# A change to a kernel

A Trainium2 kernel in raw Bass. Each change is traced through the code before it is run; then its result is given, and at the end why.

## The inputs

From the reference program:

~~~python
D_MODEL = 1024
BATCH = 1
SEQ = 256
DEPTH = 1
D_MIX = D_MODEL
D_A = D_MIX // 2
D_B = D_MIX - D_A
HEAD_CH = 64
N_HEADS_A = D_A // HEAD_CH
N_HEADS_B = D_B // HEAD_CH
CONV_A_WIDTH = 3
CONV_B_WIDTH = 31
D_IN = 3 * D_A + 2 * D_B
N_GROUPS = 4
EXPERTS_PER_GROUP = 8
N_EXPERTS = N_GROUPS * EXPERTS_PER_GROUP
TOP_K_IN_GROUP = 2
D_EXPERT = D_MODEL // 2
EPS = 1e-6
DEPTH_2 = 2
CHUNK = 64
HEAD_DIM = 64
H_A = 8
LEFT_CHUNKS = 8
REL_MAX = 256
H_B = 4
H_C = 8
H_IDX = 4
D_IDX = 64
TOPK_MAX = 256
H_X = 4
MEM_LEN = 256
D_FF = -(-8 * D_MODEL // (3 * 256)) * 256
QB = 128
ROPE_THETA = 10000.0
W_A = H_A * HEAD_DIM
W_B = H_B * 2 * HEAD_DIM
W_C = H_C * HEAD_DIM
IN_SPLITS = (W_A, W_A, W_A, W_B, W_B, W_B, W_C, W_C, W_C, H_IDX * D_IDX, D_IDX, H_IDX, 3 * D_MODEL)
N_IN = 3 * W_A + 3 * W_B + 3 * W_C + H_IDX * D_IDX + D_IDX + H_IDX + 3 * D_MODEL
REL_TABLE = CHUNK + REL_MAX
_drawn_inputs = setup_inputs
def setup_inputs(seed=0):
    out = dict(first_inputs(seed))
    for name, value in second_inputs(seed + 1).items():
        if name != "x":
            out[name + "_2"] = value
    return out
def setup_inputs(seed=0):
    import zlib
    import numpy as np
    out = dict(_drawn_inputs(seed))
    spreads = {}
    factors = {'b_route_group': 8.0, 'b_route_expert': 3.048, 'norm_cross_2': 6.014, 'mem_norm_2': 4.153}
    for name, (base, spread) in spreads.items():
        noise = np.random.default_rng([zlib.crc32(name.encode()), seed]).standard_normal(out[name].shape)
        drawn = base * np.exp(spread * noise) if base else spread * noise
        out[name] = __import__('jax').numpy.asarray(drawn.astype(out[name].dtype))
    for name, factor in factors.items():
        out[name] = (out[name] * factor).astype(out[name].dtype)
    return out
~~~

## The kernel

This version passes the check below. Parts that the changes do not touch are left out, as marked.

~~~python
from contextlib import ExitStack
import numpy as np
# ... lines 3 to 8 stand in the diff
AX = mybir.AxisListType
P = 128
SEQ = 256
D = 1024
KD = D // P
TT = SEQ // P
HALF = 512
# ... lines 16 to 21 left out
N_EXPERTS = N_GROUPS * PER_GROUP
# ... lines 23 to 33 left out
SCALE = float(CH) ** -0.5
NEG = -1.0e30
# ... lines 36 to 41 stand in the diff
CONST = {}
_at = 0
# ... lines 44 to 65 left out
MIX_PIECES = [("w_in", c) for c in (3, 4, 0, 2, 1)] + [("w_out", 0), ("w_out", 1)]
Q_A, K_A, V_A, Q_B, K_B, V_B, Q_C, K_C, V_C = (("in", 512 * i, 512) for i in range(9))
IDX = ("in", 4608, 324)
GATES = [("in", 4932 + 512 * i, 512) for i in range(6)]
DOWN = [(0, 3), (3, 6), (6, 9), (9, 12), (12, 15), (15, 18), (18, 22)]
LAYER_PIECES = ([Q_A, K_A, V_A, Q_B, K_B, V_B, IDX] + GATES[:2] + [Q_C, K_C, V_C] + GATES[2:]
# ... lines 72 to 78 stand in the diff
LAST = ["n_last", "out0", "out1"]
# ... lines 80 to 96 left out
WORK = ([("norm", "mix"), ("lam",), ("proj", 0, "qa"), ("proj", 1, "ka"), ("proj_v", 2, "va"),
# ... lines 98 to 101 left out
        + [("index", 0), ("index", 1), ("proj", 9, "qc"), ("proj", 10, "kc"), ("rope", 3, "qc"),
           ("proj_v", 11, "vc"), ("rope", 4, "kc")]
        + attention(8, 24, gate_parts((9, 13, 17, 21), 12, 2))
        + [("subln",)] + [("up", 16 + b, b) for b in range(3)]
# ... lines 106 to 111 stand in the diff
        kind = w[0]
        if kind == "norm":
            names.append(f"l_{w[1]}")
        elif kind in ("proj", "proj_v"):
# ... lines 116 to 146 left out
        assert name not in at, name
# ... lines 148 to 155 left out
def build(nc, x, mem, cst, vec1, vec2, relpad, w_in, w_out, w1, w3, w2, w_in_2, w_up_a, w_up_b, w_up_c,
# ... lines 157 to 165 left out
    with ExitStack() as ctx:
        def sb(name, shape, dt=F32):
            return ctx.enter_context(nc.sbuf_tensor(name, shape, dt))
# ... lines 169 to 175 stand in the diff
        consts = sb("consts", [P, N_CONST])
        memT = sb("memT", [P, KD, SEQ])
        std = sb("std", [P, SEQ])
# ... lines 179 to 186 left out
        win = sb("win", [P, 8, SEQ])
# ... lines 188 to 203 left out
        def g2(name):
            a, b = VEC2[name]
            return v2[:, a:b]
        ident = c("ident")
        def view(t, at, *dims):
            n = int(np.prod(dims))
            ap = t[:, at:at + n]
            if len(dims) == 2:
                return ap.rearrange("p (a b) -> p a b", a=dims[0])
            if len(dims) == 3:
                return ap.rearrange("p (a b c) -> p a b c", a=dims[0], b=dims[1])
            return ap
# ... lines 216 to 222 left out
        yT = view(big, 0, KD, SEQ)
# ... lines 224 to 233 left out
        gates = view(big, 0, 24, SEQ)
# ... lines 235 to 246 left out
        used = [0]
# ... lines 248 to 269 left out
        ring_full = [sem(f"ring_full{i}") for i in range(RING)]
# ... lines 271 to 276 stand in the diff
         credit_moe, sel_ready, gathered, xs_ready, w1_done, w3_done, silu1_ready, hid_ready, hidT_done, hidT_ready,
# ... lines 278 to 284 stand in the diff
            "credit_moe sel_ready gathered xs_ready w1_done w3_done silu1_ready hid_ready hidT_done hidT_ready "
# ... lines 286 to 292 stand in the diff
            d, n = seats[name]
            eng.wait_ge(duo_free[d], l * layer_tenancies[d] + n + 1)
        def freed(eng, name, l=0):
            d, n = seats[name]
            eng.wait_ge(duo_free[d], l * layer_tenancies[d] + n + 2)
        def free_of(name):
# ... lines 299 to 314 stand in the diff
                linked[0] += 1
                ins.then_inc(chain, 1)
                eng.wait_ge(chain, index * per + linked[0])
# ... lines 318 to 334 left out
        def _(sp):
            sp.dma_start(consts[:], cst).then_inc(consts_in, 16)
            sp.dma_start(mtok, mem.rearrange("b (t p) d -> p (b t) d", p=P)).then_inc(mem_in, 16)
# ... lines 338 to 341 left out
            for i, (name, col) in enumerate(MIX_PIECES):
# ... lines 343 to 345 left out
                sp.dma_start(view(ring[:, i % RING, :], 0, KD, HALF),
                             src[:, :, col * HALF:(col + 1) * HALF]).then_inc(ring_full[i % RING], 16)
            def load_pair(q, n):
                for at, done, src, k in ((0, w1_done, w1_v, KD), (2, w3_done, w3_v, KD), (4, w2_done, w2_v, 4)):
                    sp.wait_ge(done, n + 1)
# ... lines 351 to 357 left out
            sp.wait_ge(passes_ready, 1)
# ... lines 359 to 364 left out
            sp.wait_ge(w2_done, n_pass * PAIRS + 1)
            sp.sem_inc(held, 1)
            with sp.Fori(0, LAYERS) as l:
                sp.wait_ge(h_ready, l * 3 + 4)
# ... lines 369 to 379 stand in the diff
                    if kind == "in":
                        _, at, n = piece
                        dst, src = view(slot, 0, KD, n), rows(w_in_2, KD)[:, :, at:at + n]
                    elif kind == "up":
                        w = (w_up_a, w_up_b, w_up_c)[piece[1]]
                        dst, src = view(slot, 0, 4, D), rows(w, 4)
                    elif kind == "out":
                        a = piece[1] * HALF
                        dst, src = view(slot, 0, KD, HALF), rows(w_out_2, KD)[:, :, a:a + HALF]
                    elif kind == "q_x":
                        dst, src = view(slot, 0, KD, SEQ), rows(w_q_x, KD)
                    elif kind == "kv_x":
                        dst, src = view(slot, 0, KD, HALF), rows(w_kv_x, KD)
                    elif kind == "o_x":
                        dst, src = view(slot, 0, 2, D), rows(w_o_x, 2)
                    elif kind == "gu":
# ... lines 396 to 407 stand in the diff
        @block.tensor
        def _(pe):
            mm = pe.matmul
            def transpose_tokens(names, src):
                for half, name in enumerate(names):
                    enter(pe, name)
                    to = view(duo(name), 0, 4, SEQ)
# ... lines 415 to 419 left out
            def sums(name, mean, source, chunks, l=0):
                enter(pe, name, l)
# ... lines 422 to 437 stand in the diff
            pe.wait_ge(x_in, 16)
# ... lines 439 to 441 left out
            pe.wait_ge(sq_ready, 2)
# ... lines 443 to 449 stand in the diff
            sums("ln_var", c("mean_mixb"), sq, 4)
            pe.wait_ge(sq_ready, 4)
            for half in range(2):
                name = f"heads{half}"
                enter(pe, name)
                for k in range(4):
                    last = mm(view(duo(name), 0, 4, SEQ)[:, k, :], c("mean_head"), sq[:, half * 4 + k, :],
                              start=True, stop=True)
# ... lines 458 to 464 stand in the diff
            enter(pe, "tok0")
            enter(pe, "tok1")
            for half in range(2):
                to = duo(f"tok{half}")
# ... lines 469 to 491 left out
            with pe.Fori(0, n_pass) as p:
                with pe.Fori(0, PAIRS) as q:
# ... lines 494 to 531 left out
                    for half, d in enumerate((0, 3)):
                        for k in range(4):
                            kk = half * 4 + k
                            last = mm(view(psum[:, d, :], 0, 4, SEQ)[:, k, :], ysb[:, kk * P:(kk + 1) * P], selwT,
                                      start=True, stop=True)
                        last.then_inc(scat_done, 1)
# ... lines 538 to 543 stand in the diff
                    kind = w[0]
                    if kind == "norm":
                        at = {"mix": 0, "cross": 2, "ffn": 3}[w[1]]
# ... lines 547 to 570 stand in the diff
                                mm(to[:, o * SEQ:(o + 1) * SEQ], wx[:, k, o * P:(o + 1) * P], hT[:, k, :],
                                   start=(k == 0), stop=(k == KD - 1))
                        for half in range(2):
                            for k in range(KD):
                                mm(to[half * 64:half * 64 + 64, 512:512 + SEQ], wx[:, k, 256:320], hT[:, k, :],
                                   start=(k == 0), stop=(k == KD - 1))
                        for t in range(TT):
# ... lines 578 to 584 stand in the diff
                        enter(pe, f"r_{name}", l)
                        to = view(duo(f"r_{name}"), 0, 4, SEQ)
# ... lines 587 to 589 left out
                    elif kind == "index":
# ... lines 591 to 595 left out
                        for h in range(4):
                            cc, r = h // 2, h % 2
                            rows = slice(64 * r, 64 * r + 64)
                            last = mm(duo(name)[:, r * 512 + cc * SEQ:r * 512 + cc * SEQ + nk],
# ... lines 600 to 615 stand in the diff
                        if u == 0:
# ... lines 617 to 660 left out
                    elif kind == "subln":
                        pe.wait_ge(sq_ready, l * 4 + 6 + 2)
                        enter(pe, "subln", l)
                        for k in range(4):
                            last = mm(view(duo("subln"), 0, 4, SEQ)[:, k, :], c("mean_sub"), sq[:, k, :],
# ... lines 666 to 680 stand in the diff
                            for o in range(4):
                                oo = half * 4 + o
# ... lines 683 to 700 stand in the diff
                                mm(to[:, o, :], wk[:, k, o * P:(o + 1) * P], memT[:, k, :],
                                   start=(k == 0), stop=(k == KD - 1))
                        for t in range(TT):
# ... lines 704 to 715 stand in the diff
                            for o in range(4):
                                oo = half * 4 + o
# ... lines 718 to 733 stand in the diff
                                    last = mm(view(duo(f"dn_{oo // 4}"), 0, 4, SEQ)[:, oo % 4, :],
# ... lines 735 to 741 stand in the diff
            for t in range(TT):
                enter(pe, f"out{t}")
# ... lines 744 to 747 left out
        def _(act_e):
# ... lines 749 to 751 left out
            def copy(out_ap, in_ap):
                return nca.activation(out_ap, in_ap, ACT.Copy)
            def root(name, sums_no, l=0, per=0):
                act_e.wait_ge(sums_done, l * per + sums_no)
                return f(std[:], duo(name)[:, 0:SEQ], ACT.Sqrt, bias=eps[:])
            for d in range(DUOS):
                act_e.sem_inc(duo_free[d], 1)
            for half in range(2):
                act_e.wait_ge(turned, half + 1)
                copy(hT[:, half * 4:half * 4 + 4, :], view(duo(f"mem{half}"), 0, 4, SEQ)).then_inc(free_of(f"mem{half}"), 1)
# ... lines 762 to 800 left out
            for t in range(TT):
                act_e.wait_ge(turned, 5 + t)
                copy(htok[:, t, :], duo(f"tok{t}")).then_inc(free_of(f"tok{t}"), 1)
# ... lines 804 to 809 left out
            with act_e.Fori(0, n_pass) as p:
                with act_e.Fori(0, PAIRS) as q:
                    n = p * PAIRS + q
                    act_e.wait_ge(gathered, n + 1)
                    copy(xs, view(psum[:, 0, :], 0, KD, P)).then_inc(xs_ready, 1)
                    copy(selwT, psum[:, 3, 0:SEQ]).then_inc(xs_ready, 1)
# ... lines 816 to 818 left out
                    copy(hidT, view(psum[:, 3, 512:1024], 0, 4, P)).then_inc(hidT_ready, 1)
                    act_e.wait_ge(w2_done, n + 2)
                    copy(ysb, psum[:, 2, :]).then_inc(ysb_ready, 1)
            act_e.wait_ge(scat_added, n_pass * (2 * PAIRS) + 2)
            f(sq[:], xT[:], ACT.Square).then_inc(sq_ready, 1)
# ... lines 824 to 832 stand in the diff
                        elif w[1] == "cross":
# ... lines 834 to 838 left out
                        f(sq[:], xT[:], ACT.Square).then_inc(sq_ready, 1)
# ... lines 840 to 862 stand in the diff
                    elif kind == "scores":
                        u = w[1]
                        _, _, _, nk, _, _ = unit_aps(u)
# ... lines 866 to 870 left out
                    elif kind == "turn":
                        u = w[1]
                        ukind, _, _, nk, _, _ = unit_aps(u)
                        n = nk * (1 if ukind == "B" else 2)
                        act_e.wait_ge(probsT_done, l * N_UNITS + u + 1)
                        copy(probsT[:, u % 2, 0:n], duo(f"u_{u}")[:, 0:n]).then_inc(probsT_ready, 1)
# ... lines 877 to 890 left out
                    elif kind == "subln":
                        freed(act_e, "u_15", l)
                        act_e.wait_ge(rope_ready, l * 5 + 5)
                        f(sq[:, 0:4], outs[:, 1], ACT.Square).then_inc(sq_ready, 1)
# ... lines 895 to 909 stand in the diff
            act_e.wait_ge(x_ready, LAYERS + 1)
            f(sq[:], xT[:], ACT.Square).then_inc(sq_ready, 1)
            root("n_last", 8 + 4 * LAYERS + 1).then_inc(std_ready, 1)
            for t in range(TT):
                act_e.wait_ge(turned, 7 + t)
                copy(otok[:, t, :], duo(f"out{t}")).then_inc(otok_ready, 1)
        @block.vector
        def _(v):
# ... lines 918 to 930 stand in the diff
            v.memset(ub, 0.0).then_inc(pad_ready, 1)
# ... lines 932 to 1053 left out
            v.sem_inc(scat_added, 2)
            slots = c("iota").unsqueeze(1).unsqueeze(1).broadcast_to([P, TT, 2, SLOTS])
            with v.Fori(0, n_pass) as p:
                with v.Fori(0, PAIRS) as q:
# ... lines 1058 to 1064 left out
                    for half, d in enumerate((0, 3)):
                        v.wait_ge(scat_done, n * 2 + half + 1)
                        part = xT[:, half * 4:half * 4 + 4, :]
                        v.tensor_tensor(part, part, view(psum[:, d, :], 0, 4, SEQ), ALU.add).then_inc(scat_added, 1)
                v.tensor_scalar(rank, rank, -float(SLOTS), None, ALU.add).then_inc(shifted, 1)
                v.wait_ge(shifted, p + 1)
            v.wait_ge(scat_added, n_pass * (2 * PAIRS) + 2)
            norm("n_final", 7, xT, g1("norm_final"), xT)
            v.wait_ge(h_ready, 4)
# ... lines 1074 to 1085 stand in the diff
                        link(v.tensor_tensor(dots, lv[:, :, 0, :], lv[:, :, 1, :], ALU.mult))
                        v.tensor_reduce(lam[:, 0:2], dots, AX.X, ALU.add).then_inc(lam_dot, 1)
# ... lines 1088 to 1092 left out
                    elif kind == "rope":
# ... lines 1094 to 1101 left out
                        v.tensor_tensor(heads[name][:, 0:k], heads[name][:, 0:k], sq[:, 0:k], ALU.add
# ... lines 1103 to 1109 stand in the diff
                    elif kind == "scores":
                        u = w[1]
                        ukind, cc, qt, nk, _, _ = unit_aps(u)
# ... lines 1113 to 1144 left out
                    elif kind == "index":
# ... lines 1146 to 1148 left out
                        v.sem_inc(free_of(f"i_{t}"), 1)
# ... lines 1150 to 1154 left out
                        for _ in range(TOPK // 8):
                            v.sem_inc(held, 1)
                            link(v.max(top8[:], sc))
                            v.sem_inc(held, 1)
# ... lines 1159 to 1161 left out
                    elif kind == "subln":
                        v.wait_ge(std_ready, l * 4 + 7 + 2)
                        v.sem_inc(free_of("subln"), 1)
                        link(v.reciprocal(sq[:, 4:8], sq[:, 4:8]))
                        v.scalar_tensor_tensor(outs[:, 1], outs[:, 1], lam[:, 3:4], sq[:, 4:8], ALU.mult, ALU.mult
# ... lines 1167 to 1173 stand in the diff
                            name = f"up_{b}_{half}"
                            y = hT[:, half * 4:half * 4 + 4, :]
# ... lines 1176 to 1180 left out
                            if b:
                                ins = v.tensor_tensor(y, y, term, ALU.add)
                                if b == 2 and half == 1:
                                    ins.then_inc(mixed_ready, 1)
# ... lines 1185 to 1191 stand in the diff
                            v.tensor_tensor(part, part, view(duo(name), 0, 4, SEQ), ALU.add).then_inc(free_of(name), 1)
                    elif kind == "gate_up":
                        i = w[2]
                        v.wait_ge(silu_ready, l * (KF // 2) + i + 1)
# ... lines 1196 to 1202 stand in the diff
                        v.tensor_tensor(xT[:, 4:8], xT[:, 4:8], view(duo("dn_1"), 0, 4, SEQ), ALU.add).then_inc(x_ready, 1)
                        v.wait_ge(x_ready, l + 2)
                        v.sem_inc(free_of("dn_1"), 1)
# ... lines 1206 to 1209 left out
        def _(pool):
            pool.wait_ge(consts_in, 32)
            with pool.Fori(0, LAYERS) as l:
                for w in WORK:
# ... lines 1214 to 1220 left out
                    elif kind == "gates" and w[3] == 3:
                        g = w[2]
                        freed(pool, f"g_{g}", l)
                        pool.sem_inc(held, 1)
# ... lines 1225 to 1236 left out
    for to in range(P):
# ... lines 1238 to 1278 left out
        layers.append(np.concatenate([parts2[n] for n in VEC2], 1))
# ... lines 1280 to 1291 left out
~~~

## The check

Each version is built for the chip and then run in the instruction-level simulator with its race detector on. The run must end, and the outputs must be finite and agree with the reference within bounds. A version can fail by a data race, a semaphore race, a deadlock, NaN or inf, wrong values, a read of memory that it has not written, or a refusal by the build. The simulator fills memory that was never written with NaN and refuses most reads of bytes that still belong to an earlier tile.

## Change 1, to the kernel above

~~~diff
--- before.py
+++ after.py
@@ -3,6 +3,7 @@
 import concourse.bass as bass
 from concourse import mybir
 F32 = mybir.dt.float32
+F32R = mybir.dt.float32r
 I32 = mybir.dt.int32
 ALU = mybir.AluOpType
 ACT = mybir.ActivationFunctionType
@@ -36,6 +37,8 @@
 LAYER_LINKS = 124
 TAKEN = -3.0e38
 RING = 6
+RAW = 3
+PARTS = 4
 PIECE = 4096
 DUOS = 4
 DUO = 1024
@@ -72,7 +75,13 @@
                 + [("up", b) for b in range(3)] + [("out", 0), ("out", 1), ("q_x",), ("kv_x",), ("o_x",)]
                 + [("gu", i) for i in range(KF // 2)] + [("down", i) for i in range(len(DOWN))])
 N_MIX, N_LAYER = len(MIX_PIECES), len(LAYER_PIECES)
-assert N_LAYER % RING == 0
+assert N_LAYER % RAW == 0
+def is_split(piece):
+    return piece[0] == "gu" or (piece[0] == "in" and piece[2] == HALF)
+SPLIT_THROUGH = [4 * sum(is_split(p) for p in LAYER_PIECES[:i + 1]) for i in range(N_LAYER)]
+DIRECT_THROUGH = [sum(not is_split(p) for p in LAYER_PIECES[:i + 1]) for i in range(N_LAYER)]
+N_CHUNKS, N_DIRECT = SPLIT_THROUGH[-1], DIRECT_THROUGH[-1]
+LOADS = [2 if p[0] == "gu" else 1 for p in LAYER_PIECES]
 EARLY = (["mem0", "mem1", "x0", "x1", "n_mem", "n_mix"] + [f"win{i}" for i in range(5)]
          + ["ln_mean", "ln_var", "heads0", "heads1", "wout0", "wout1", "n_ffn", "tok0", "tok1", "logits", "rank"])
 LATE = ["n_final"]
@@ -106,6 +115,23 @@
         + [("out", 19, 0), ("out", 20, 1), ("norm", "cross"), ("cross_q", 21), ("cross_kv", 22)]
         + attention(24, 28, {}) + [("cross_o", 23), ("norm", "ffn")]
         + [("gate_up", 24 + i, i) for i in range(KF // 2)] + [("down",)])
+def with_splits(work):
+    out, split, used = [], 0, 0
+    piece_of = [i for i, p in enumerate(LAYER_PIECES) if is_split(p) for _ in range(4)]
+    direct_left = [i for i, p in enumerate(LAYER_PIECES) if not is_split(p)]
+    for w in work:
+        used += {"proj": 4, "proj_v": 4, "gate_up": 4, "gates": 1}.get(w[0], 0)
+        while (split < N_CHUNKS and split < used + PARTS - 1
+               and not (direct_left and direct_left[0] <= piece_of[split] - RAW)):
+            out.append(("split", split))
+            split += 1
+        assert split >= used
+        out.append(w)
+        if direct_left and w[0] in ("index_proj", "up", "out", "cross_q", "cross_kv", "cross_o"):
+            assert direct_left.pop(0) == w[1]
+    assert split == used == N_CHUNKS
+    return out
+WORK_SPLIT = with_splits(WORK)
 def tenants(work):
     names = []
     for w in work:
@@ -169,7 +195,13 @@
         def sem(name):
             return ctx.enter_context(nc.semaphore(name))
         psum = ctx.enter_context(nc.psum_tensor("psum", [P, DUOS, DUO], F32))
-        ring = sb("ring", [P, RING, PIECE])
+        with ExitStack() as first_block:
+            ring = first_block.enter_context(nc.sbuf_tensor("ring", [P, RING, PIECE], F32))
+        raw = sb("raw", [P, RAW, PIECE])
+        w_hi = sb("w_hi", [P, PARTS, KD * P], F32R)
+        w_lo = sb("w_lo", [P, PARTS, KD * P], F32R)
+        h_hi = sb("h_hi", [P, KD, SEQ], F32R)
+        h_lo = sb("h_lo", [P, KD, SEQ], F32R)
         xT = sb("xT", [P, KD, SEQ])
         hT = sb("hT", [P, KD, SEQ])
         sq = sb("sq", [P, KD, SEQ])
@@ -271,6 +303,7 @@
         moe_full = [sem(f"moe_full{i}") for i in range(RING)]
         duo_free = [sem(f"duo_free{i}") for i in range(DUOS)]
         piece_done = sem("piece_done")
+        raw_full = [sem(f"raw_full{i}") for i in range(RAW)]
         (consts_in, mem_in, x_in, vec2_in, turned, sq_ready, sums_done, std_ready, h_ready, x_ready,
          dve_chain, act_chain, pad_ready, conv_a_ready, gate_b_ready, ub_ready, yb_raw, centred, silu_b, y_ready,
          logits_done, gexp_ready, gneg_ready, d12_ready, e12_ready, member_ready, ranks_done, passes_ready,
@@ -278,7 +311,7 @@
          w2_done, ysb_ready, scat_done, scat_added, moe_chain,
          lam_dot, lam_exp, rot_done, cos_ready, rope_ready, idx_raw, idx_done, relu_ready, selneg_ready,
          scores_done, rowmax_ready, exp_ready, probs_ready, probsT_done, probsT_ready, attn_done, subln_ready,
-         gates_ready, held, conv_ready, shifted, kx_ready, mixed_ready, silu_ready, layer_chain, last_chain, otok_ready, out_done) = (sem(n) for n in (
+         direct_done, chunk_used, w_hi_ready, w_lo_ready, h_half, h_hi_ready, h_lo_ready, gates_ready, held, conv_ready, shifted, kx_ready, mixed_ready, silu_ready, layer_chain, last_chain, otok_ready, out_done) = (sem(n) for n in (
             "consts_in mem_in x_in vec2_in turned sq_ready sums_done std_ready h_ready x_ready "
             "dve_chain act_chain pad_ready conv_a_ready gate_b_ready ub_ready yb_raw centred silu_b y_ready "
             "logits_done gexp_ready gneg_ready d12_ready e12_ready member_ready ranks_done passes_ready "
@@ -286,7 +319,7 @@
             "w2_done ysb_ready scat_done scat_added moe_chain "
             "lam_dot lam_exp rot_done cos_ready rope_ready idx_raw idx_done relu_ready selneg_ready "
             "scores_done rowmax_ready exp_ready probs_ready probsT_done probsT_ready attn_done subln_ready "
-            "gates_ready held conv_ready shifted kx_ready mixed_ready silu_ready layer_chain last_chain otok_ready out_done").split())
+            "direct_done chunk_used w_hi_ready w_lo_ready h_half h_hi_ready h_lo_ready gates_ready held conv_ready shifted kx_ready mixed_ready silu_ready layer_chain last_chain otok_ready out_done").split())
         def duo(name):
             return psum[:, seats[name][0], :]
         def enter(eng, name, l=0):
@@ -299,16 +332,41 @@
             return duo_free[seats[name][0]]
         def slot_of(i):
             return ring[:, i % RING, :]
-        def done_piece(eng, i, l=0):
-            eng.wait_ge(piece_done, l * N_LAYER + i + 1)
-        def loads_by(i):
-            pieces = MIX_PIECES + LAYER_PIECES
-            n = [2 if piece[0] == "gu" else 1 for piece in pieces]
-            return (sum(n[j] for j in range(i % RING, i + 1, RING)),
-                    sum(n[j] for j in range(N_MIX, len(pieces)) if j % RING == i % RING))
-        def arrived(eng, i, l=0):
-            slot_loads, layer_loads = loads_by(i)
-            eng.wait_ge(ring_full[i % RING], (l * layer_loads + slot_loads) * 16)
+        def done_piece(eng, i):
+            eng.wait_ge(piece_done, i + 1)
+        def arrived(eng, i):
+            eng.wait_ge(ring_full[i % RING], (i // RING + 1) * 16)
+        def raw_of(i):
+            return raw[:, i % RAW, :]
+        def raw_arrived(eng, i, l):
+            so_far = sum(LOADS[j] for j in range(i % RAW, i + 1, RAW))
+            a_layer = sum(LOADS[j] for j in range(i % RAW, N_LAYER, RAW))
+            eng.wait_ge(raw_full[i % RAW], (l * a_layer + so_far) * 16)
+        def product_done(eng, i, l):
+            if is_split(LAYER_PIECES[i]):
+                eng.wait_ge(chunk_used, l * N_CHUNKS + SPLIT_THROUGH[i] + PARTS)
+            else:
+                eng.wait_ge(direct_done, l * N_DIRECT + DIRECT_THROUGH[i] + RAW)
+        def raw_free(eng, i, l):
+            before, back = (i - RAW, 0) if i >= RAW else (i - RAW + N_LAYER, 1)
+            if is_split(LAYER_PIECES[before]):
+                assert not back
+                eng.wait_ge(w_lo_ready, l * N_CHUNKS + SPLIT_THROUGH[before])
+            else:
+                eng.wait_ge(direct_done, l * N_DIRECT + DIRECT_THROUGH[before] + RAW - back * N_DIRECT)
+        def chunk_source(n):
+            i = next(j for j in range(N_LAYER) if SPLIT_THROUGH[j] > n)
+            return i, n - (SPLIT_THROUGH[i] - 4)
+        def chunk_raw(n):
+            i, o = chunk_source(n)
+            whole = view(raw_of(i), 0, KD, HALF)
+            return whole[:, 2 * o:2 * o + 2, :] if is_values(i) else whole[:, :, o * P:(o + 1) * P]
+        def is_values(i):
+            return LAYER_PIECES[i] in (V_A, V_B, V_C)
+        def chunk_part(parts, n):
+            i, _ = chunk_source(n)
+            dims = (2, HALF) if is_values(i) else (KD, P)
+            return view(parts[:, n % PARTS, :], 0, *dims)
         def linker(eng, chain, per=0, index=0):
             linked = [0]
             def link(ins):
@@ -369,11 +427,9 @@
                 sp.dma_start(v2[:], vec2[bass.ds(l, 1)].rearrange("a p n -> (a p) n")).then_inc(vec2_in, 16)
                 window = bass.AP(relpad.tensor, l * (8 * REL_ROW), [[1, P], [REL_ROW, 8], [1, SEQ]])
                 sp.dma_start(win[:], window).then_inc(vec2_in, 16)
-                first = N_MIX
-                for i, piece in enumerate(LAYER_PIECES):
-                    j = first + i
-                    sp.wait_ge(piece_done, l * N_LAYER + j - RING + 1)
-                    slot = ring[:, j % RING, :]
+                for j, piece in enumerate(LAYER_PIECES):
+                    raw_free(sp, j, l)
+                    slot = raw_of(j)
                     kind = piece[0]
                     def rows(w, k):
                         return w[bass.ds(l, 1)].rearrange("a (k p) n -> (a p) k n", p=P)
@@ -396,12 +452,12 @@
                         a = piece[1] * 2 * P
                         dst = view(slot, 0, KD, 2, 2 * P)
                         src = w_gu[bass.ds(l, 1)].rearrange("a (k p) (g n) -> (a p) k g n", p=P, g=2)[:, :, :, a:a + 2 * P]
-                        sp.dma_start(dst[:, :, 0, :], src[:, :, 0, :]).then_inc(ring_full[j % RING], 16)
+                        sp.dma_start(dst[:, :, 0, :], src[:, :, 0, :]).then_inc(raw_full[j % RAW], 16)
                         dst, src = dst[:, :, 1, :], src[:, :, 1, :]
                     else:
                         a, b = DOWN[piece[1]]
                         dst, src = view(slot, 0, b - a, D), rows(w_down, KF)[:, a:b, :]
-                    sp.dma_start(dst, src).then_inc(ring_full[j % RING], 16)
+                    sp.dma_start(dst, src).then_inc(raw_full[j % RAW], 16)
             sp.wait_ge(otok_ready, 2)
             sp.dma_start(out.rearrange("b (t p) d -> p (b t) d", p=P), otok).then_inc(out_done, 16)
             sp.wait_ge(out_done, 16)
@@ -422,16 +478,28 @@
                 for k in range(chunks):
                     last = mm(duo(name)[:, 0:SEQ], mean, source[:, k, :], start=(k == 0), stop=(k == chunks - 1))
                 last.then_inc(sums_done, 1)
-            def project(i, name, rhs, l=0, chunks=4, k_chunks=KD, width=HALF, signal=None):
-                arrived(pe, i, l)
+            def project(w, name, rhs, done, l=0, chunks=4, k_chunks=KD, width=HALF):
                 enter(pe, name, l)
-                w = view(slot_of(i), 0, k_chunks, width)
+                w = view(w, 0, k_chunks, width)
                 to = view(duo(name), 0, 4, SEQ)
                 for o in range(chunks):
                     for k in range(k_chunks):
                         last = mm(to[:, o, :], w[:, k, o * P:(o + 1) * P], rhs[:, k, :],
                                   start=(k == 0), stop=(k == k_chunks - 1))
-                last.then_inc(piece_done, 1)
+                last.then_inc(done, 1)
+            def split_chunk(i, o, to, l):
+                n = SPLIT_THROUGH[i] - 4 + o
+                pe.wait_ge(w_lo_ready, l * N_CHUNKS + n + 1)
+                hi, lo = chunk_part(w_hi, n), chunk_part(w_lo, n)
+                for k in range(KD):
+                    mm(to, hi[:, k, :], h_hi[:, k, :], start=(k == 0), stop=False)
+                    mm(to, hi[:, k, :], h_lo[:, k, :], start=False, stop=False)
+                    last = mm(to, lo[:, k, :], h_hi[:, k, :], start=False, stop=(k == KD - 1))
+                last.then_inc(chunk_used, 1)
+            def split_project(i, name, l):
+                enter(pe, name, l)
+                for o in range(4):
+                    split_chunk(i, o, view(duo(name), 0, 4, SEQ)[:, o, :], l)
             pe.wait_ge(consts_in, 32)
             pe.wait_ge(mem_in, 16)
             transpose_tokens(("mem0", "mem1"), mtok)
@@ -443,7 +511,8 @@
             sums("n_mix", c("mean_model"), sq, KD)
             pe.wait_ge(h_ready, 2)
             for i in range(5):
-                project(i, f"win{i}", hT)
+                arrived(pe, i)
+                project(slot_of(i), f"win{i}", hT, piece_done)
             pe.wait_ge(conv_ready, 1)
             sums("ln_mean", c("mean_mixb"), cb, 4)
             pe.wait_ge(sq_ready, 3)
@@ -458,7 +527,8 @@
                 last.then_inc(sums_done, 1)
             pe.wait_ge(y_ready, 1)
             for i in range(2):
-                project(5 + i, f"wout{i}", yT)
+                arrived(pe, 5 + i)
+                project(slot_of(5 + i), f"wout{i}", yT, piece_done)
             pe.wait_ge(sq_ready, 5)
             sums("n_ffn", c("mean_model"), sq, KD)
             pe.wait_ge(h_ready, 3)
@@ -538,6 +608,8 @@
             pe.wait_ge(scat_added, n_pass * (2 * PAIRS) + 2)
             pe.wait_ge(sq_ready, 6)
             sums("n_final", c("mean_model"), sq, KD)
+            pe.sem_inc(chunk_used, PARTS)
+            pe.sem_inc(direct_done, RAW)
             with pe.Fori(0, LAYERS) as l:
                 norm_no = 0
                 for w in WORK:
@@ -547,24 +619,33 @@
                         pe.wait_ge(sq_ready, l * 4 + 6 + at + 1)
                         sums(f"l_{w[1]}", c("mean_model"), sq, KD, l)
                         pe.wait_ge(h_ready, l * 3 + 4 + norm_no + 1)
+                        if w[1] != "cross":
+                            pe.wait_ge(h_lo_ready, l * 4 + (2 if w[1] == "mix" else 4))
                         norm_no += 1
                     elif kind == "proj":
-                        project(N_MIX + w[1], f"p_{w[2]}", hT, l)
+                        split_project(w[1], f"p_{w[2]}", l)
                     elif kind == "proj_v":
-                        i, name = N_MIX + w[1], f"p_{w[2]}"
-                        arrived(pe, i, l)
+                        i, name = w[1], f"p_{w[2]}"
                         enter(pe, name, l)
-                        wv = view(slot_of(i), 0, KD, HALF)
-                        for t in range(TT):
-                            for k in range(KD):
-                                last = mm(duo(name)[:, t * 512:(t + 1) * 512], hT[:, k, t * P:(t + 1) * P], wv[:, k, :],
-                                          start=(k == 0), stop=(k == KD - 1))
-                        last.then_inc(piece_done, 1)
+                        for o in range(4):
+                            n = SPLIT_THROUGH[i] - 4 + o
+                            pe.wait_ge(w_lo_ready, l * N_CHUNKS + n + 1)
+                            hi, lo = chunk_part(w_hi, n), chunk_part(w_lo, n)
+                            for t in range(TT):
+                                to = duo(name)[:, t * 512:(t + 1) * 512]
+                                for j in range(2):
+                                    k = 2 * o + j
+                                    tok = slice(t * P, (t + 1) * P)
+                                    mm(to, h_hi[:, k, tok], hi[:, j, :], start=(k == 0), stop=False, skip_group_check=True)
+                                    mm(to, h_hi[:, k, tok], lo[:, j, :], start=False, stop=False, skip_group_check=True)
+                                    last = mm(to, h_lo[:, k, tok], hi[:, j, :], start=False, stop=(k == KD - 1),
+                                              skip_group_check=True)
+                            last.then_inc(chunk_used, 1)
                     elif kind == "index_proj":
-                        i = N_MIX + w[1]
-                        arrived(pe, i, l)
+                        i = w[1]
+                        raw_arrived(pe, i, l)
                         enter(pe, "p_idx", l)
-                        wx = view(slot_of(i), 0, KD, 324)
+                        wx = view(raw_of(i), 0, KD, 324)
                         to = duo("p_idx")
                         for o in range(2):
                             for k in range(KD):
@@ -578,7 +659,7 @@
                             for k in range(KD):
                                 last = mm(to[:, 768 + 4 * t:772 + 4 * t], hT[:, k, t * P:(t + 1) * P], wx[:, k, 320:324],
                                           start=(k == 0), stop=(k == KD - 1))
-                        last.then_inc(piece_done, 1)
+                        last.then_inc(direct_done, 1)
                     elif kind == "rope":
                         r, name = w[1], w[2]
                         freed(pe, f"p_{name}", l)
@@ -600,16 +681,10 @@
                                       qiT[rows, cc, t * P:(t + 1) * P], qiT[rows, 2, 0:nk], start=True, stop=True)
                         last.then_inc(idx_done, 1)
                     elif kind == "gates":
-                        i, name, o = N_MIX + w[1], f"g_{w[2]}", w[3]
+                        i, name, o = w[1], f"g_{w[2]}", w[3]
                         if o == 0:
-                            arrived(pe, i, l)
                             enter(pe, name, l)
-                        wg = view(slot_of(i), 0, KD, HALF)
-                        for k in range(KD):
-                            last = mm(duo(name)[:, o * SEQ:(o + 1) * SEQ], wg[:, k, o * P:(o + 1) * P], hT[:, k, :],
-                                      start=(k == 0), stop=(k == KD - 1))
-                        if o == 3:
-                            last.then_inc(piece_done, 1)
+                        split_chunk(i, o, duo(name)[:, o * SEQ:(o + 1) * SEQ], l)
                     elif kind == "scores":
                         u = w[1]
                         ukind, cc, qt, nk, qb, kb = unit_aps(u)
@@ -666,15 +741,15 @@
                                       start=True, stop=True)
                         last.then_inc(sums_done, 1)
                     elif kind == "up":
-                        i, b = N_MIX + w[1], w[2]
+                        i, b = w[1], w[2]
                         if b == 0:
                             freed(pe, "u_7", l)
                         elif b == 1:
                             pe.wait_ge(subln_ready, l + 1)
                         else:
                             freed(pe, "u_23", l)
-                        arrived(pe, i, l)
-                        wu = view(slot_of(i), 0, 4, D)
+                        raw_arrived(pe, i, l)
+                        wu = view(raw_of(i), 0, 4, D)
                         for half in range(2):
                             enter(pe, f"up_{b}_{half}", l)
                             to = view(duo(f"up_{b}_{half}"), 0, 4, SEQ)
@@ -683,18 +758,20 @@
                                 for k in range(4):
                                     last = mm(to[:, o, :], wu[:, k, oo * P:(oo + 1) * P], outs[:, b, k, :],
                                               start=(k == 0), stop=(k == 3))
-                        last.then_inc(piece_done, 1)
+                        last.then_inc(direct_done, 1)
                     elif kind == "out":
                         if w[2] == 0:
                             pe.wait_ge(mixed_ready, l + 1)
-                        project(N_MIX + w[1], f"out_{w[2]}", hT, l)
+                        raw_arrived(pe, w[1], l)
+                        project(raw_of(w[1]), f"out_{w[2]}", hT, direct_done, l)
                     elif kind == "cross_q":
-                        project(N_MIX + w[1], "xq", hT, l, chunks=2, width=SEQ)
+                        raw_arrived(pe, w[1], l)
+                        project(raw_of(w[1]), "xq", hT, direct_done, l, chunks=2, width=SEQ)
                     elif kind == "cross_kv":
-                        i = N_MIX + w[1]
-                        arrived(pe, i, l)
+                        i = w[1]
+                        raw_arrived(pe, i, l)
                         enter(pe, "xkv", l)
-                        wk = view(slot_of(i), 0, KD, HALF)
+                        wk = view(raw_of(i), 0, KD, HALF)
                         to = view(duo("xkv"), 0, 4, SEQ)
                         for o in range(2):
                             for k in range(KD):
@@ -704,12 +781,12 @@
                             for k in range(KD):
                                 last = mm(to[:, 2 + t, :], memT[:, k, t * P:(t + 1) * P], wk[:, k, SEQ:2 * SEQ],
                                           start=(k == 0), stop=(k == KD - 1))
-                        last.then_inc(piece_done, 1)
+                        last.then_inc(direct_done, 1)
                     elif kind == "cross_o":
-                        i = N_MIX + w[1]
-                        arrived(pe, i, l)
+                        i = w[1]
+                        raw_arrived(pe, i, l)
                         freed(pe, "u_27", l)
-                        wo = view(slot_of(i), 0, 2, D)
+                        wo = view(raw_of(i), 0, 2, D)
                         for half in range(2):
                             enter(pe, f"xo_{half}", l)
                             to = view(duo(f"xo_{half}"), 0, 4, SEQ)
@@ -718,16 +795,16 @@
                                 for k in range(2):
                                     last = mm(to[:, o, :], wo[:, k, oo * P:(oo + 1) * P], ox[:, k, :],
                                               start=(k == 0), stop=(k == 1))
-                        last.then_inc(piece_done, 1)
+                        last.then_inc(direct_done, 1)
                     elif kind == "gate_up":
-                        project(N_MIX + w[1], f"gu_{w[2]}", hT, l)
+                        split_project(w[1], f"gu_{w[2]}", l)
                     elif kind == "down":
                         for half in range(2):
                             enter(pe, f"dn_{half}", l)
                         for j, (a, b) in enumerate(DOWN):
-                            i = N_MIX + 35 + j
-                            arrived(pe, i, l)
-                            wd = view(slot_of(i), 0, b - a, D)
+                            i = 35 + j
+                            raw_arrived(pe, i, l)
+                            wd = view(raw_of(i), 0, b - a, D)
                             for f in range(a, b):
                                 freed(pe, f"gu_{f // 2}", l)
                                 for oo in range(8):
@@ -735,7 +812,7 @@
                                               wd[:, f - a, oo * P:(oo + 1) * P], act[:, f, :],
                                               start=(f == 0 and oo % 2 == 0), stop=(f == KF - 1),
                                               skip_group_check=True)
-                            last.then_inc(piece_done, 1)
+                            last.then_inc(direct_done, 1)
             pe.wait_ge(sq_ready, 6 + 4 * LAYERS + 1)
             sums("n_last", c("mean_model"), sq, KD)
             pe.wait_ge(h_ready, 4 + 3 * LAYERS + 1)
@@ -824,9 +901,16 @@
             root("n_final", 8).then_inc(std_ready, 1)
             with act_e.Fori(0, LAYERS) as l:
                 norm_no = 0
-                for w in WORK:
+                for w in WORK_SPLIT:
                     kind = w[0]
-                    if kind == "norm":
+                    if kind == "split":
+                        n = w[1]
+                        i, o = chunk_source(n)
+                        if o == 0:
+                            raw_arrived(act_e, i, l)
+                        act_e.wait_ge(chunk_used, l * N_CHUNKS + n + 1)
+                        copy(chunk_part(w_hi, n), chunk_raw(n)).then_inc(w_hi_ready, 1)
+                    elif kind == "norm":
                         name = f"l_{w[1]}"
                         if w[1] == "mix":
                             act_e.wait_ge(x_ready, l + 1)
@@ -840,23 +924,31 @@
                         act_e.wait_ge(h_ready, l * 3 + 4 + norm_no)
                         norm_no += 1
                         root(name, 8 + {"mix": 0, "cross": 2, "ffn": 3}[w[1]] + 1, l, 4).then_inc(std_ready, 1)
+                        if w[1] != "cross":
+                            for half in range(2):
+                                if half == 0:
+                                    act_e.wait_ge(h_half, l * 2 + (1 if w[1] == "mix" else 2))
+                                else:
+                                    act_e.wait_ge(h_ready, l * 3 + 4 + norm_no)
+                                copy(h_hi[:, half * 4:half * 4 + 4, :], hT[:, half * 4:half * 4 + 4, :]
+                                     ).then_inc(h_hi_ready, 1)
                     elif kind == "lam":
                         act_e.wait_ge(lam_dot, l + 1)
                         f(lam[:, 0:2], lam[:, 0:2], ACT.Exp).then_inc(lam_exp, 1)
                     elif kind == "proj":
-                        done_piece(act_e, N_MIX + w[1], l)
+                        product_done(act_e, w[1], l)
                         name = w[2]
                         copy(heads[name], view(duo(f"p_{name}"), 0, 4, SEQ)).then_inc(free_of(f"p_{name}"), 1)
                     elif kind == "proj_v":
-                        done_piece(act_e, N_MIX + w[1], l)
+                        product_done(act_e, w[1], l)
                         name = w[2]
                         copy(values[name], view(duo(f"p_{name}"), 0, TT, HALF)).then_inc(free_of(f"p_{name}"), 1)
                     elif kind == "index_proj":
-                        done_piece(act_e, N_MIX + w[1], l)
+                        product_done(act_e, w[1], l)
                         copy(qiT[:], view(duo("p_idx"), 0, 3, SEQ)).then_inc(idx_raw, 1)
                     elif kind == "gates":
                         if w[3] == 3:
-                            done_piece(act_e, N_MIX + w[1], l)
+                            product_done(act_e, w[1], l)
                             g = w[2]
                             f(gates[:, 4 * g:4 * g + 4, :], view(duo(f"g_{g}"), 0, 4, SEQ), ACT.Tanh, scale=0.5
                               ).then_inc(free_of(f"g_{g}"), 1)
@@ -895,15 +987,15 @@
                         act_e.wait_ge(sums_done, l * 4 + 8 + 2)
                         f(sq[:, 4:8], view(duo("subln"), 0, 4, SEQ), ACT.Sqrt, bias=eps[:]).then_inc(std_ready, 1)
                     elif kind == "cross_q":
-                        done_piece(act_e, N_MIX + w[1], l)
+                        product_done(act_e, w[1], l)
                         copy(qx, view(duo("xq"), 0, 2, SEQ)).then_inc(free_of("xq"), 1)
                     elif kind == "cross_kv":
-                        done_piece(act_e, N_MIX + w[1], l)
+                        product_done(act_e, w[1], l)
                         copy(kx, view(duo("xkv"), 0, 2, SEQ)).then_inc(kx_ready, 1)
                         copy(vx, view(duo("xkv"), 512, TT, SEQ)).then_inc(free_of("xkv"), 1)
                     elif kind == "gate_up":
                         i = w[2]
-                        done_piece(act_e, N_MIX + w[1], l)
+                        product_done(act_e, w[1], l)
                         if i >= 2:
                             freed(act_e, f"gu_{i - 2}", l)
                         f(probs[:, i % 2], view(duo(f"gu_{i}"), 0, 2, SEQ), ACT.Silu).then_inc(silu_ready, 1)
@@ -918,13 +1010,15 @@
             link, linked = linker(v, dve_chain)
             def wide(ap, shape):
                 return ap.broadcast_to(shape)
-            def norm(name, std_no, src, gain, dst, l=0, per=0):
+            def norm(name, std_no, src, gain, dst, l=0, per=0, halves=False):
                 v.wait_ge(std_ready, l * per + std_no)
                 link(v.reciprocal(rstd[:], std[:]))
                 for k in range(KD):
                     last = v.scalar_tensor_tensor(dst[:, k, :], src[:, k, :], gain[:, k:k + 1], rstd[:], ALU.mult, ALU.mult)
                     if k == 0:
                         last.then_inc(free_of(name), 1)
+                    if k == 3 and halves:
+                        last.then_inc(h_half, 1)
                 last.then_inc(h_ready, 1)
             v.memset(eps[:], EPS).then_inc(pad_ready, 1)
             v.memset(ua, 0.0).then_inc(pad_ready, 1)
@@ -1074,12 +1168,25 @@
             v.sem_inc(x_ready, 1)
             with v.Fori(0, LAYERS) as l:
                 link, linked = linker(v, layer_chain, LAYER_LINKS, l)
-                for w in WORK:
+                for w in WORK_SPLIT:
                     kind = w[0]
-                    if kind == "norm":
+                    if kind == "split":
+                        n = w[1]
+                        i, o = chunk_source(n)
+                        v.wait_ge(w_hi_ready, l * N_CHUNKS + n + 1)
+                        v.tensor_tensor(chunk_part(w_lo, n), chunk_raw(n), chunk_part(w_hi, n).bitcast(F32), ALU.subtract
+                                        ).then_inc(w_lo_ready, 1)
+                    elif kind == "norm":
                         if w[1] == "mix":
                             v.wait_ge(vec2_in, l * 32 + 32)
-                        norm(f"l_{w[1]}", 7 + {"mix": 0, "cross": 2, "ffn": 3}[w[1]] + 1, xT, g2(f"norm_{w[1]}"), hT, l, 4)
+                        norm(f"l_{w[1]}", 7 + {"mix": 0, "cross": 2, "ffn": 3}[w[1]] + 1, xT, g2(f"norm_{w[1]}"), hT, l, 4,
+                             halves=w[1] != "cross")
+                        if w[1] != "cross":
+                            for half in range(2):
+                                part = slice(half * 4, half * 4 + 4)
+                                v.wait_ge(h_hi_ready, l * 4 + (0 if w[1] == "mix" else 2) + half + 1)
+                                v.tensor_tensor(h_lo[:, part, :], hT[:, part, :], h_hi[:, part, :].bitcast(F32),
+                                                ALU.subtract).then_inc(h_lo_ready, 1)
                     elif kind == "lam":
                         lv = view(g2("lambda"), 0, 2, 2, CH)
                         dots = view(score, 0, 2, CH)
@@ -1103,7 +1210,7 @@
                                         ).then_inc(rope_ready, 1)
                         v.wait_ge(rope_ready, l * 5 + r + 1)
                     elif kind == "index_proj":
-                        done_piece(v, N_MIX + w[1], l)
+                        product_done(v, w[1], l)
                         v.wait_ge(idx_raw, l + 1)
                         v.tensor_scalar(wi[:].rearrange("p t h -> p (t h)"), duo("p_idx")[:, 768:776], 0.5, None,
                                         ALU.mult).then_inc(free_of("p_idx"), 1)
@@ -1167,7 +1274,7 @@
                                                ).then_inc(subln_ready, 1)
                     elif kind == "up":
                         b = w[2]
-                        done_piece(v, N_MIX + w[1], l)
+                        product_done(v, w[1], l)
                         if b == 0:
                             v.wait_ge(gates_ready, l * 6 + 6)
                         for half in range(2):
@@ -1185,7 +1292,7 @@
                                 else:
                                     link(ins)
                     elif kind in ("out", "cross_o"):
-                        done_piece(v, N_MIX + w[1], l)
+                        product_done(v, w[1], l)
                         for half in ([w[2]] if kind == "out" else range(2)):
                             name = f"out_{half}" if kind == "out" else f"xo_{half}"
                             part = xT[:, half * 4:half * 4 + 4, :]
@@ -1196,7 +1303,7 @@
                         v.tensor_tensor(act[:, 2 * i:2 * i + 2, :], probs[:, i % 2], view(duo(f"gu_{i}"), 512, 2, SEQ),
                                         ALU.mult).then_inc(free_of(f"gu_{i}"), 1)
                     elif kind == "down":
-                        done_piece(v, N_MIX + N_LAYER - 1, l)
+                        product_done(v, N_LAYER - 1, l)
                         v.tensor_tensor(xT[:, 0:4], xT[:, 0:4], view(duo("dn_0"), 0, 4, SEQ), ALU.add
                                         ).then_inc(free_of("dn_0"), 1)
                         freed(v, "dn_0", l)
~~~

### Trace

1. Hunks, in the diff's order.
 - F32R is named, and RAW=3 and PARTS=4 are set.
 - Pieces are classed by `is_split`, with `SPLIT_THROUGH`, `DIRECT_THROUGH` and `LOADS`.
 - `with_splits` builds `WORK_SPLIT`.
 - `ring` is released, then `raw`, `w_hi`, `w_lo`, `h_hi`, `h_lo` are allocated.
 - `raw_full` and seven semaphores are added; the wait helpers are rewritten.
 - SP fills `raw` in the layer loop.
 - PE uses split products for proj, proj_v, gates and gate_up, and direct ones elsewhere.
 - PE pre-increments `chunk_used` by 4 and `direct_done` by 3.
 - ACT writes `w_hi` and `h_hi`; DVE writes `w_lo` and `h_lo`, with `h_half` at k=3.

2. Counts. Pieces 0-5 are QKV A and B, 6 is IDX, 7-8 gates, 9-11 C, 12-15 gates, 16-18 up, 19-20 out, 21-23 cross, 24-34 gu, 35-41 down. So N_LAYER=42 and 42 % 3 = 0. Split pieces are 9+6+11=26, giving N_CHUNKS=104 and N_DIRECT=16. Uses are 6·4+3·4+24+11·4=104, equal to N_CHUNKS.

3. Space and overlay. Per partition, `ring` is 6·16384=98304 bytes. The new tensors are 49152+16384+16384+8192+8192=98304. They fit exactly over the released ring, so no total grows. Can a layer write land while MoE matmuls still read the ring? SP runs `sp.wait_ge(w2_done, n_pass * PAIRS + 1)` before the layer loop. That follows the last w2 product, and w1 and w3 feed it. ACT's first write to `w_hi` follows `raw_arrived(act_e, 0, 0)`, so it inherits that order through the DMA. The first three splits stand before `norm mix`, because `split < 0 + 3` is tested first. `h_hi`, `w_lo` and `h_lo` therefore come after it too. The MoE load lines are partly left out, but the same SP wait also guarded the old reloads of the ring.

4. Raw slots. For j=0, l=0, `before`=39 and back=1: the wait is 14+3-16=1; j=1 gives 2 and j=2 gives 3. PE's `sem_inc(direct_done, RAW)` meets all three. At j=3, before=0 is split: `w_lo_ready >= 4`, by which ACT and DVE have both read all four chunks. At j=9, before=6: `direct_done >= 1+3`, the index product. At l=1, j=0 needs 17, which is 3+14, the finish of piece 39. Each overwrite follows its last reader.

5. Arrival counts. For piece 24, slot 0 holds 0,3,...,24, nine loads with gu counted twice, so ten, and the wait is 160. A half-landed gu pair cannot reach the count, because the earlier loads on that slot had to land before their slot was freed. Does another DMA share the semaphore in flight? Piece 27 is issued only after `w_lo_ready` covers piece 24. No early fill is possible.

6. Part slots. Chunk n uses n%4. ACT waits `chunk_used >= n+1`: n=0 needs 1 of the initial 4; n=4 needs 5, chunk 0 consumed; n=104 (l=1) needs 105=4+101, chunk 100 consumed, slot 0. DVE waits `w_hi_ready >= n+1`, so it inherits the same order for `w_lo`. PE waits `w_lo_ready >= n+1`, which covers both parts. Could ACT overwrite `w_hi` while DVE still reads it? Chunk n-4 was used by PE only after its `w_lo_ready`, so no.

7. Deadlock question: ACT and DVE run splits ahead of evacuations. Before a proj with `used`=4, splits reach n=6, waiting for 7, that is chunk 2 of this same proj. PE needs for it its duo and w_lo of chunk 2, issued earlier; ACT's pending evacuation of that proj is not needed. For gates, n=used+2 waits for the previous gate chunk, whose predecessors in WORK have all been passed by ACT and DVE. The question about evacuation closes there.

8. Does a split need a raw slot held by a direct piece not yet reached? Piece 9 waits until IDX is popped, since `direct_left[0] <= 9 - 3` holds before. Piece 7 before index_proj needs only piece 4 split. Piece 24 is held until piece 21 is popped. Down pieces start at 35 and block no split. The next layer's chunk 0 needs piece 39 finished, and its inputs precede it on ACT and DVE. `assert split >= used` and the pop assertion check the order at build. For l=1, SP's `h_ready >= 7` is met by layer 0's three norms.

9. Norm counts. `h_half` is 1 at mix and 2 at ffn per layer; ACT waits l*2+1 or +2. Its second wait has norm_no=1, giving 5, and at ffn norm_no=3, giving 7, both equal to DVE's totals. `h_hi_ready` gives 1,2 then 3,4; PE waits `h_lo_ready` 2 and 4. DVE's read of its own hT comes after ACT's answer to a completion increment, so the stale-read hazard that the Trainium skill's VectorE page describes for back-to-back instructions is closed. Can `h_hi` be replaced too early? At ffn, DVE has passed the `out` and `cross_o` products, after all gates on PE. At the next mix it has passed `product_done(v, 41, l)`.

10. Shapes. proj: raw [P,8,128] from a row of 512, into 1024 elements. proj_v: `2*o:2*o+2` gives [P,2,512], also 1024. gu rows hold gate 256 then up 256, so chunks 0-1 and 2-3 land as before in the duo. Every matmul output is at most 512 fp32, one bank.

11. PSUM accumulation. In proj_v, t=0 and t=1 have separate banks, `start` only at k=0 and `stop` only at k=7. Interleaving therefore never clears the other sum. The PSUM page of the Trainium skill says a first matmul clears its whole bank's bits but not its data. In `split_chunk`, chunk 1 starts after chunk 0 of that bank is complete, so the finished columns stay. No one reads a duo until `product_done`: for piece 0, `chunk_used >= 8`, four products.

12. Operands. Both operands of each split matmul are F32R in SBUF, and every byte is written by ACT or DVE with an F32R output. DVE reads the high part through `.bitcast(F32)`, same width. hi·h_hi + hi·h_lo + lo·h_hi drops only lo·lo, a second-order term. The Trainium skill does not say how F32R rounds on write. If the write did not round, lo would be zero and F32R accuracy would remain. Selection projections (index, routing) still read full fp32 hT.

13. Semaphore setup. The PE pre-increments are issued before any product that increments the same semaphores, and PE is the only incrementer of both. They signal no completed matmul, so the sequencer-versus-engine warning does not bite. Early `arrived` for mix pieces: i=6 waits 32 on slot 0, its second load.

14. Weighing. No race, cycle or bad count was found. The riskiest access is the new tensors over the old ring, closed by SP's `w2_done` wait followed through `raw_full`. What remains is F32R accuracy and how the builder treats a released tensor. The forecast is a pass.

Verdict before the run: it passes the check (chance of passing: 83 in 100).

### Result

The version passed the check.

## Why change 1 passed

A near version deadlocked:

~~~text
DeadlockException: Deadlock detected!
simulate(): machine quiescent with 23 timeline(s) still parked — deadlock:
  Core 0: SP waits for PE, PE waits for DVE, DVE waits for ACT, ACT waits for SP.
  The program has branches, so an instruction said to be still to come may never run.
  Core 0: SP is stuck at I-8142 (FusedRegOps, just before kernel.py:459): direct_done (Sem180) is 4 and must be >= 5. PE I-1776 (Matmult, kernel.py:659) adds 1 on each pass of its loop, and PE is stuck in that loop at I-3025; 15 mor
~~~

From that version to this one:

~~~diff
--- before.py
+++ after.py
@@ -117,17 +117,18 @@
         + [("gate_up", 24 + i, i) for i in range(KF // 2)] + [("down",)])
 def with_splits(work):
-    out, n = [("split", j) for j in range(PARTS - 1)], 0
-    def ahead(chunks):
-        nonlocal n
-        todo = [("split", j + PARTS - 1) for j in range(n, n + chunks) if j + PARTS - 1 < N_CHUNKS]
-        n += chunks
-        return todo
+    out, split, used = [], 0, 0
+    piece_of = [i for i, p in enumerate(LAYER_PIECES) if is_split(p) for _ in range(4)]
+    direct_left = [i for i, p in enumerate(LAYER_PIECES) if not is_split(p)]
     for w in work:
-        if w[0] in ("proj", "proj_v", "gate_up"):
-            out += ahead(4)
-        elif w[0] == "gates":
-            out += ahead(1)
+        used += {"proj": 4, "proj_v": 4, "gate_up": 4, "gates": 1}.get(w[0], 0)
+        while (split < N_CHUNKS and split < used + PARTS - 1
+               and not (direct_left and direct_left[0] <= piece_of[split] - RAW)):
+            out.append(("split", split))
+            split += 1
+        assert split >= used
         out.append(w)
-    assert n == N_CHUNKS
+        if direct_left and w[0] in ("index_proj", "up", "out", "cross_q", "cross_kv", "cross_o"):
+            assert direct_left.pop(0) == w[1]
+    assert split == used == N_CHUNKS
     return out
 WORK_SPLIT = with_splits(WORK)
~~~

The place most likely to break is where ACT and DVE run splits ahead of their evacuations, across a run of direct pieces. The last gates piece, 15, ends at chunk 59, and chunk 60 belongs to piece 24. Piece 24 can be loaded only after pieces 16 to 21 have passed through three raw slots.

The near version placed split 60 before the gates chunk 57. Its message says `direct_done` is 4 and must reach 5. By the code, 4 is the initial 3 plus the index product. The 5 is 3 plus `DIRECT_THROUGH[16]`, so SP waits to load piece 19 until `up` 0 is done. ACT waits for SP, likely at `raw_arrived` for piece 24. DVE waits for ACT, and PE for DVE, before `up` 0.

Now `not (direct_left and direct_left[0] <= piece_of[split] - RAW)` holds chunk 60 while `direct_left[0]` is 16 to 21. Piece 21 leaves the list once `cross_q` is placed. The same test holds piece 9 behind piece 6. `assert split >= used` rejects an order that delays a split past its product.

The rule comes from the code: an in-order engine must not wait for a slot whose release needs work placed later on that engine.

The trace in hindsight. The forecast was right. Step 8 decided it: piece 24 is held until piece 21 is popped, and piece 9 until IDX. Step 7's counts also recount: chunk 6 waits for 7, the first three uses plus the initial 4. Step 3 leaned in part on left-out MoE load lines, and step 12 left F32R rounding open. The pass settles both for the check only: the values agree within bounds and the overlay on the old ring raises no race. Behaviour on a chip is not run.

To carry over. When one engine prefetches through a ring shared with pieces that another engine consumes directly, find for each prefetched piece the release of its slot, and check that no work behind the prefetch on the same engine is needed for that release.
